# A change to a kernel

A Trainium2 kernel in raw Bass. Each change is traced through the code before it is run; then its result is given, and at the end why.

## The inputs

From the reference program:

~~~python
D_MODEL = 1024
BATCH = 1
SEQ = 256
DEPTH = 1
DEC_BATCH = 1
DEC_SEQ = 256
PAST_LEN = 128
PLE_DIM = 256
EPS = 1e-6
CONV_K = 4
SSD_HEADS = 16
SSD_HEAD_DIM = 64
SSD_INNER = SSD_HEADS * SSD_HEAD_DIM
SSD_GROUPS = 4
SSD_STATE = 128
SSD_XBC = SSD_INNER + 2 * SSD_GROUPS * SSD_STATE
SSD_CHUNK = 128
GDN_HEADS = 8
GDN_HEAD_DIM = 128
GDN_INNER = GDN_HEADS * GDN_HEAD_DIM
GDN_CHUNK = 64
PEER_HEADS = 8
PEER_KEYS = 128
PEER_EXPERTS = PEER_KEYS * PEER_KEYS
PEER_QDIM = 256
PEER_TOPK = 16
PEER_BLOCK = 128
IN_SIZES = (SSD_INNER, SSD_XBC, 2 * SSD_HEADS, 3 * GDN_INNER, GDN_INNER, 2 * GDN_HEADS, 2 * GDN_HEADS, D_MODEL, D_MODEL)
IN_COLS = sum(IN_SIZES)
IN_SPLITS = tuple(int(s) for s in np.cumsum(IN_SIZES)[:-1])
kernel_name = 'hybrid_bissd_bigdn_peer_encoder'
~~~

The reference program's inputs, by name, type and shape:

~~~text
x_prompt: float32 [1, 256, 1024]
x_sample: float32 [1, 256, 1024]
p_prompt: float32 [1, 1, 256, 256]
p_sample: float32 [1, 1, 256, 256]
norm_mix: float32 [1, 1024]
w_in: float32 [1, 1024, 9280]
ssd_conv_w: float32 [1, 4, 2048]
ssd_conv_b: float32 [1, 2048]
ssd_a_log: float32 [1, 2, 16]
ssd_dt_bias: float32 [1, 2, 16]
ssd_d: float32 [1, 16]
ssd_norm: float32 [1, 1024]
w_ssd_out: float32 [1, 1024, 1024]
gdn_conv_w: float32 [1, 4, 3072]
gdn_a_log: float32 [1, 2, 8]
gdn_dt_bias: float32 [1, 2, 8]
gdn_norm: float32 [1, 128]
w_gdn_out: float32 [1, 1024, 1024]
w_out: float32 [1, 1024, 1024]
norm_ffn: float32 [1, 1024]
peer_query: float32 [1, 1024, 2048]
peer_keys: float32 [1, 8, 2, 128, 128]
expert_u: float32 [1, 16384, 1024]
expert_v: float32 [1, 16384, 1024]
norm_ple: float32 [1, 1024]
w_ple_gate: float32 [1, 1024, 1024]
w_ple_proj: float32 [1, 256, 1024]
norm_final: float32 [1024]
~~~

## The kernel

This version passes the check below. Parts that the changes do not touch are left out, as marked.

~~~python
import collections
import numpy as np
import concourse.bass as bass
from concourse import mybir
from concourse.alu_op_type import AluOpType as ALU
ACT = mybir.ActivationFunctionType
AX = mybir.AxisListType
F32 = mybir.dt.float32
F32R = mybir.dt.float32r
U32 = mybir.dt.uint32
P = 128
SEQS = 2
L = 256
T = SEQS * L
TT = T // P
TS = L // P
D = 1024
KT = D // P
# ... lines 19 to 29 left out
DENSE = 3
TD = DENSE * P
PICK = T // P - DENSE
# ... lines 33 to 65 left out
        self.k += 1
        ins.then_inc(self.sem, 1)
        self.eng.wait_ge(self.sem, self.value())
def hold(eng, m, sem, value):
    eng.wait_ge(sem, value)
    eng.sem_inc(m.held[eng.engine], 1)
# ... lines 72 to 77 stand in the diff
        assert self.at + size <= self.end, (name, self.at + size - self.end)
        t = self.nc.alloc_sbuf_tensor_at(f"{name}_sb", shape, dt, offset=self.at)
        self.at += size
        return t
def bits32(x):
    return x.bitcast(F32)
class M:
    pass
KB = 1024
AT_XT, AT_OG, AT_CH, AT_WORK, AT_END = 57.25, 73.25, 89.25, 169.25, 222.5
AT_SCORES = 57.25
KB_DOWN = 56
KB_SELECTED = 1.5
# ... lines 91 to 96 stand in the diff
    base = nc.sbuf_base + -nc.sbuf_base % 64
    def sem(name):
        m.sems.append(nc.alloc_semaphore(name=name))
        return m.sems[-1]
    def region(start, end):
        return Region(nc, base + int(start * KB), base + int(end * KB))
    m.sem, m.region = sem, region
    m.held = {e.engine: nc.alloc_semaphore(name=n) for e, n in ((nc.scalar, "act_passed_a_wait"), (nc.gpsimd, "pool_passed_a_wait"))}
    r = region(0, AT_XT)
    m.sq = r.take("squares", [P, len(SQUARES), P])
    m.colp = r.take("column_params", [P, COLS])
    m.rowp = r.take("row_params", [P, ROWS])
    r.take("beside_256", [P, 32])
    h_at = r.at
    m.h = r.take("h", [P, TT, D])
    m.h_region = lambda: Region(nc, h_at, h_at + 16 * KB)
    rows_at = r.at
    m.nh = r.take("n_high", [P, KT, T], F32R)
    m.nl = r.take("n_low", [P, KT, T], F32R)
    m.rows = nc.alloc_sbuf_tensor_at("expert_rows_sb", [P, ROW_SLOTS, D], F32, offset=rows_at)
    m.stat = r.take("stat", [P, 3, TT])
    m.eps = r.take("eps", [P, 1])
    m.ps = nc.alloc_psum_tensor("ps", [P, 8, CW], F32)
    m.gate_pre = nc.dram_tensor("gate_pre", (SIDE, P, T), F32, kind="Internal").ap()
    m.gain_row = nc.dram_tensor("ple_gain_row", (1, D), F32, kind="Internal").ap()
    m.g_dense = nc.dram_tensor("g_dense", (PEER_K, P, TD), F32, kind="Internal").ap()
    mixer_stages(nc, m)
    expert_stages(nc, m)
    end_stage(nc, m)
def products(pe, out, stationary, moving, ready=lambda k: None):
    n = len(stationary)
    for k, ((ah, al), (bh, bl)) in enumerate(zip(stationary, moving)):
        ready(k)
        pe.matmul(out, ah, bh, start=k == 0, stop=False)
        pe.matmul(out, ah, bl, start=False, stop=False)
        last = pe.matmul(out, al, bh, start=False, stop=k == n - 1)
    return last
# ... lines 134 to 142 left out
class NormT:
    def __init__(self, nc, m, region, tag, col):
        self.nc, self.m, self.col = nc, m, col
        self.xs = region.take(f"{tag}_scaled", [P, TT, D])
# ... lines 147 to 149 left out
    def act(self, act, ready=lambda tt: None, between=lambda: None):
# ... lines 151 to 158 left out
        for kt in range(KT):
            act.wait_ge(self.turned, kt + 1)
            act.activation(m.nh[:, kt, :], m.ps[:, kt, :], ACT.Copy,
                           scale=m.colp[:, self.col + kt:self.col + kt + 1]).then_inc(self.high_done, 1)
    def dve(self, dve):
# ... lines 164 to 171 left out
        for kt in range(KT):
            dve.wait_ge(self.high_done, kt + 1)
            dve.scalar_tensor_tensor(m.nl[:, kt, :], m.ps[:, kt, :], m.colp[:, self.col + kt:self.col + kt + 1],
                                     bits32(m.nh[:, kt, :]), ALU.mult, ALU.subtract).then_inc(self.out_done, 1)
# ... lines 176 to 183 left out
class NormTiles(NormT):
    def act(self, act, ready=lambda tt: None, between=lambda: None):
# ... lines 186 to 199 left out
        for kt in range(KT):
            act.wait_ge(self.turned, kt + 1)
            act.activation(m.nh[:, kt, :], m.ps[:, kt, :], ACT.Copy,
                           scale=m.colp[:, self.col + kt:self.col + kt + 1]).then_inc(self.high_done, 1)
    def dve(self, dve, ready=lambda: None):
# ... lines 205 to 219 left out
        for kt in range(KT):
            dve.wait_ge(self.high_done, kt + 1)
            dve.scalar_tensor_tensor(m.nl[:, kt, :], m.ps[:, kt, :], m.colp[:, self.col + kt:self.col + kt + 1],
                                     bits32(m.nh[:, kt, :]), ALU.mult, ALU.subtract).then_inc(self.out_done, 1)
def mixer_stages(nc, m):
    m.xt = m.region(AT_XT, AT_OG).take("ssd_tokens", [P, TT, D])
    m.og = m.region(AT_OG, AT_CH).take("gdn_tokens", [P, TT, D])
    m.ch = m.region(AT_CH, AT_WORK).take("channels", [P, N_CONV, T])
    r = m.region(AT_END - 4.25, AT_END)
# ... lines 229 to 238 left out
def project_stage(nc, m):
    m.vt = m.ch[:, CH_X:CH_X + 8, :].rearrange("p (t a) n -> p t (a n)", t=TT)
    m.kt = m.ch[:, CH_V:CH_V + 8, :].rearrange("p (t a) n -> p t (a n)", t=TT)
    norm = NormTiles(nc, m, m.region(AT_CH, AT_WORK), "mix_norm", COL_MIX)
    x_in = [m.sem(f"tokens{tt}_loaded") for tt in range(TT)]
    eye_in, col_in, const_in = m.sem("eye_loaded"), m.sem("columns_loaded"), m.sem("constants_loaded")
    CC = 2 * P
# ... lines 246 to 254 left out
    small_r, w_r, split_r = m.region(AT_XT, AT_OG), m.region(AT_OG, AT_CH), m.region(AT_WORK, AT_END - 4.25)
# ... lines 256 to 260 left out
    small_t = small_r.take("small_t", [64, T])
    s2 = split_r.take("squares_of", [P, SQUARED, T])
    wh, wl = split_r.take("w_high", [P, 2, KT, CC], F32R), split_r.take("w_low", [P, 2, KT, CC], F32R)
    norms = split_r.take("norms_of", [P, T])
    norms_h, norms_l = (split_r.take(f"norms_{x}", [P, T], F32R) for x in ("high", "low"))
# ... lines 266 to 271 left out
    high, low = m.sem("w_high_done"), m.sem("w_low_done")
# ... lines 273 to 290 left out
    def turns_behind(t):
        for n, first in enumerate((CH_X + 6, CH_V + 6, CH_V + 14)):
# ... lines 293 to 299 left out
    def head_of(t):
        for n, c in enumerate(FIRST):
# ... lines 302 to 311 left out
    with nc.Block() as block:
        @block.sync
        def _(sp):
# ... lines 315 to 335 left out
            for c in range(3, CHUNKS):
                sp.wait_ge(low, c - 2)
                load(c)
        @block.gpsimd
        def _(pool):
# ... lines 341 to 344 left out
            for h in range(2):
                ks = slice(h * HALF, (h + 1) * HALF)
                pool.wait_ge(part_high, h + 1)
                pool.tensor_tensor(wl[:, 0, ks, :], w[:, 0, ks, :], bits32(wh[:, 0, ks, :]), ALU.subtract).then_inc(part_low, 1)
            pool.wait_ge(small_high, 1)
            pool.tensor_tensor(wsl[:, :, :], ws[:, :, :], bits32(wsh[:, :, :]), ALU.subtract).then_inc(small_low, 1)
            for c in range(1, CHUNKS):
                pool.wait_ge(high, c)
                pool.tensor_tensor(wl[:, c % 2, :, :], w[:, c % 2, :, :], bits32(wh[:, c % 2, :, :]), ALU.subtract).then_inc(low, 1)
# ... lines 354 to 357 left out
        def _(pe):
            def tile_product(t, ready=lambda k: None):
                j = (t // 2) % 2
                f = slice((t % 2) * P, (t % 2 + 1) * P)
                if t >= 2 and t % 2 == 0:
                    pe.wait_ge(low, t // 2)
                if t >= BANKS:
                    pe.wait_ge(conv, t - BANKS + 1)
                products(pe, m.ps[:, t % BANKS, :], [(wh[:, j, k, f], wl[:, j, k, f]) for k in range(KT)],
                         [(m.nh[:, k, :], m.nl[:, k, :]) for k in range(KT)], ready).then_inc(prod, 1)
# ... lines 368 to 371 left out
            def spreads(t):
                for n in spreads_behind(t):
# ... lines 374 to 380 left out
                    for last, part in enumerate((norms_h, norms_l)):
# ... lines 382 to 385 left out
            for t in range(N_CONV):
                tile_product(t, first if t == 0 else lambda k: None)
                if t == 1:
                    pe.wait_ge(small_low, 1)
                    products(pe, m.ps[0:64, 6, :], [(wsh[:, k, :], wsl[:, k, :]) for k in range(KT)],
                             [(m.nh[:, k, :], m.nl[:, k, :]) for k in range(KT)]).then_inc(small_prod, 1)
# ... lines 392 to 406 left out
                if t == DECAYS_AT:
# ... lines 408 to 410 left out
                    for n, mask in enumerate(("le", "ge", "gt", "lt")):
# ... lines 412 to 428 left out
        def _(act):
            def split(c):
                act.wait_ge(w_in[c % 2], 16 * (c // 2 + c % 2))
                act.activation(wh[:, c % 2, :, :], w[:, c % 2, :, :], ACT.Copy).then_inc(high, 1)
            def first_weights():
                for h in range(2):
                    ks = slice(h * HALF, (h + 1) * HALF)
                    act.wait_ge(part_in[h], 16)
                    act.activation(wh[:, 0, ks, :], w[:, 0, ks, :], ACT.Copy).then_inc(part_high, 1)
# ... lines 438 to 448 left out
            def copies(t):
                for g in turns_behind(t):
                    if g % 2 == 0:
                        _, out, half, tt = turn(g)
                        act.wait_ge(turned, g + 1)
                        act.activation(out[:, tt, half * CW:(half + 1) * CW], m.ps[:, 6, :], ACT.Copy).then_inc(copied[0], 1)
# ... lines 455 to 457 left out
            act.activation(wsh[:, :, :], ws[:, :, :], ACT.Copy).then_inc(small_high, 1)
            for t in range(N_CONV):
                if t:
                    copies(t - 1)
                if t == 2:
                    act.wait_ge(small_prod, 1)
                    act.activation(small_t[:, :], m.ps[0:64, 6, :], ACT.Copy).then_inc(small_staged, 1)
                if t == 3:
                    act.wait_ge(small_turned, 1)
                    act.activation(m.small[:, :, :], m.ps[:, 7, 0:TT * 64].rearrange("p (t n) -> p t n", n=64),
                                   ACT.Copy).then_inc(small_out, 1)
# ... lines 469 to 481 left out
                for n in range(2):
# ... lines 483 to 485 left out
                    if t == NORMS_AT[n] + 1:
                        act.wait_ge(inverted, n + 1)
                        act.activation(norms_h[:, :], norms[:, :], ACT.Copy).then_inc(split_h, 1)
# ... lines 489 to 495 left out
        def _(dve):
# ... lines 497 to 533 left out
            for t in range(N_CONV):
# ... lines 535 to 538 left out
                for n in range(2):
# ... lines 540 to 542 left out
                    if t == NORMS_AT[n] + 2:
                        dve.wait_ge(split_h, n + 1)
                        dve.tensor_tensor(norms_l[:, :], norms[:, :], bits32(norms_h[:, :]), ALU.subtract).then_inc(split_l, 1)
# ... lines 546 to 555 left out
                for n, (k, lo, hi) in enumerate(((0, 2, 0), (1, 1, 0), (3, 0, 1))):
# ... lines 557 to 567 left out
class SideGates:
    PER = 2
    TRIPS = 4
    def __init__(self, m, tag, first, second=None):
# ... lines 572 to 574 left out
        slots = [[x.take(f"{tag}_gate_{part}{n}", [P, KT, P], F32R) for part in ("high", "low")] for n, x in enumerate((r, second)) if x]
        self.wh, self.wl = ([slots[b % len(slots)][part] for b in range(self.PER)] for part in range(2))
        self.out = r.take(f"{tag}_gate_out", [P, T])
        self.loaded, self.high_done, self.low_done, self.filled, self.copied, self.stored = (
            m.sem(f"{tag}_gate_{x}") for x in ("loaded", "high_done", "low_done", "product", "copied", "stored"))
    def sp(self, sp, beside=lambda q: None):
# ... lines 581 to 596 left out
    def high(self, act, i, b):
# ... lines 598 to 602 left out
        act.activation(self.wh[b][:, :, :], self.w[:, :, :], ACT.Copy).then_inc(self.high_done, 1)
    def low(self, dve, i, b):
        dve.wait_ge(self.high_done, i * self.PER + (b + 1))
        dve.tensor_tensor(self.wl[b][:, :, :], self.w[:, :, :], bits32(self.wh[b][:, :, :]), ALU.subtract).then_inc(self.low_done, 1)
    def copy(self, act, i, b):
        hold(act, self.m, self.filled, i * self.PER + (b + 2))
        hold(act, self.m, self.stored, i * (16 * self.PER) + 16 * (b + 1))
        act.activation(self.out[:, :], self.m.ps[:, 7, :], ACT.Copy).then_inc(self.copied, 1)
# ... lines 611 to 621 left out
def ssd_stage(nc, m):
# ... lines 623 to 639 left out
    with nc.Block() as block:
# ... lines 641 to 644 left out
        def _(act):
            act.activation(dec_h[:, :, :], m.decay[:, :, 0:2 * SSD_H], ACT.Copy).then_inc(split_high, 1)
# ... lines 647 to 731 left out
        def _(dve):
            st = Steps(dve, dve_s)
            dve.wait_ge(split_high, 1)
            dve.tensor_tensor(dec_l[:, :, :], m.decay[:, :, 0:2 * SSD_H], bits32(dec_h[:, :, :]), ALU.subtract).then_inc(split_low, 1)
# ... lines 736 to 773 left out
def gdn_stage(nc, m):
# ... lines 775 to 788 left out
    steps, e, at, qk = (per(x, [P, 4, P]) for x in ("steps", "decay", "a_t", "qk"))
# ... lines 790 to 814 left out
    with nc.Block() as block:
        @block.sync
        def _(sp):
            sp.dma_start(halves[:, :, :], m.ins["halves"].rearrange("p (n c) -> p n c", c=P)).then_inc(halves_in, 16)
            sp.wait_ge(nought_made, 1)
            def clear(q):
                sp.dma_start(m.g_dense[q * CLEAR:(q + 1) * CLEAR].rearrange("j i t -> i j t"),
                             nought[:, :].unsqueeze(1).broadcast_to([P, CLEAR, TD])).then_inc(cleared, 16)
# ... lines 823 to 825 left out
        def _(act):
            act.sem_inc(side.copied, 1)
            with act.Fori(0, TRIPS) as i:
# ... lines 829 to 839 left out
                for u in U:
                    act.wait_ge(kq_done[u], i + 1)
                    kk = whole(u).rearrange("p (c a n) -> p c a n", c=2, a=2)
                    act.activation(both(vn[u]), kk[:, :, 1, :], ACT.Copy).then_inc(qk_copied[u], 1)
# ... lines 844 to 850 left out
                for lv in range(NL):
                    for u in U:
                        act.wait_ge(y_done[u], i * NL + (lv + 1))
                        act.activation(y[u], whole4(u)[:, 2:4, :], ACT.Copy).then_inc(y_copied[u], 1)
# ... lines 855 to 867 left out
                for u in U:
                    act.wait_ge(s_done[u], i + 1)
                    act.activation(st8[u], both(whole4(u)), ACT.Copy).then_inc(s_copied[u], 1)
# ... lines 871 to 876 left out
        def _(pool):
            with pool.Fori(0, TRIPS) as i:
# ... lines 879 to 885 left out
                def level(u, b):
                    pool.tensor_tensor(am[u], both(at[u]), pair(sq(m, f"lvl{b}")), ALU.mult).then_inc(levelled[u], 1)
# ... lines 888 to 907 left out
        def _(dve):
# ... lines 909 to 912 left out
            with dve.Fori(0, TRIPS) as i:
# ... lines 914 to 916 left out
                for u in U:
# ... lines 918 to 924 left out
                    dve.tensor_tensor(both(at[u]), both(at[u]), at[u][:, 2:4, :], ALU.add).then_inc(a_made[u], 1)
                for u in U:
                    dve.wait_ge(levelled[u], i * (NL + 1) + 1)
                    dve.tensor_tensor(invs[u][:, :, :], pair(sq(m, "eye")), am[u], ALU.subtract).then_inc(inv_done[u], 1)
                dve.wait_ge(halves_in, 16)
                for lv in range(NL):
# ... lines 931 to 933 left out
                    for u in U:
                        if u in DVE_LANES and lv < NL - 1:
                            dve.wait_ge(y_done[u], i * NL + (lv + 1))
                            dve.tensor_tensor(am[u], both(at[u]), pair(sq(m, f"lvl{LEVELS[lv + 1]}")), ALU.mult).then_inc(levelled[u], 1)
# ... lines 938 to 942 left out
                    for u in U:
                        dve.wait_ge(p_done[u], i * NL + (lv + 1))
                        dve.tensor_tensor(invs[u][:, :, :], invs[u][:, :, :], part4(u), ALU.subtract).then_inc(inv_done[u], 1)
# ... lines 946 to 971 left out
        def _(pe):
# ... lines 973 to 976 left out
            with pe.Fori(0, TRIPS) as i:
# ... lines 978 to 1022 left out
                for u in U:
# ... lines 1024 to 1027 left out
                    for n, it in enumerate(first):
# ... lines 1029 to 1031 left out
                for u in U:
                    pe.wait_ge(vn_done[u], i * 2 + 1)
                    pe.wait_ge(kd_done[u], i + 1)
                    for n, it in enumerate(first):
                        last = pe.matmul(whole4(u)[:, n, :], kd[u][:, n, :], vn[u][:, it, :], start=True, stop=True)
                    last.then_inc(s_done[u], 1)
                for u in U:
                    pe.wait_ge(s_copied[u], i + 1)
                    for n, it in enumerate(second):
# ... lines 1041 to 1045 left out
                for u in U:
# ... lines 1047 to 1049 left out
                    for n, it in enumerate(second):
# ... lines 1051 to 1059 left out
class Stream:
    def __init__(self, m, raw, split, tag, chunks, pieces=False):
        self.m, self.chunks, self.whole = m, chunks, 1 if pieces else 0
        self.w = raw.take(f"{tag}_slots", [P, 2, KT // 2, CW])
        self.wh = split.take(f"{tag}_high", [P, 2, KT // 2, CW], F32R)
        self.wl = split.take(f"{tag}_low", [P, 2, KT // 2, CW], F32R)
        self.loaded = [m.sem(f"{tag}_slot{j}_loaded") for j in range(2)]
        self.high_done, self.low_done, self.used, self.prod = (m.sem(f"{tag}_{x}") for x in ("high", "low", "first_half_used", "products"))
# ... lines 1068 to 1084 left out
    def high(self, act, n):
# ... lines 1086 to 1088 left out
        if n < self.whole:
            for k in range(KT // 2):
                act.wait_ge(self.piece_in[k], 16)
                act.activation(self.wh[:, 0, k, :], self.w[:, 0, k, :], ACT.Copy).then_inc(self.piece_high, 1)
# ... lines 1093 to 1096 left out
        act.activation(self.wh[:, j, :, :], self.w[:, j, :, :], ACT.Copy).then_inc(self.high_done, 1)
    def low_pieces(self, dve):
        for k in range(KT // 2):
            dve.wait_ge(self.piece_high, k + 1)
            dve.tensor_tensor(self.wl[:, 0, k, :], self.w[:, 0, k, :], bits32(self.wh[:, 0, k, :]), ALU.subtract).then_inc(self.piece_low, 1)
    def pool(self, pool):
        for n in range(self.whole, 2 * len(self.chunks)):
            j = n % 2
            pool.wait_ge(self.high_done, n + 1 - self.whole)
            pool.tensor_tensor(self.wl[:, j, :, :], self.w[:, j, :, :], bits32(self.wh[:, j, :, :]),
                               ALU.subtract).then_inc(self.low_done, 1)
    def act(self, act, pair, consume):
        self.high(act, 2 * pair + 2)
        consume()
        self.high(act, 2 * pair + 3)
    def pe(self, pe, pair, banks, free, x, token_major, ready=lambda kt: None):
        m = self.m
        for j in range(2):
# ... lines 1115 to 1117 left out
            for f in range(4):
# ... lines 1119 to 1121 left out
                for k in range(KT // 2):
# ... lines 1123 to 1127 left out
                    if token_major:
                        a, b = [y[:, kt, c] for y in x], [w[:, j, k, :] for w in (self.wh, self.wl)]
                    else:
                        a, b = [w[:, j, k, c] for w in (self.wh, self.wl)], [y[:, kt, :] for y in x]
                    for n, (u, v) in enumerate(((0, 0), (0, 1), (1, 0))):
# ... lines 1133 to 1139 left out
def merge_programs(m):
    G = (SSD_G, GDN_H)
    chunks = [m.ins["w_gates"][n] for n in (0, 1, 4, 5)]
    for a, name in enumerate(("w_ssd_out", "w_gdn_out")):
        for n in range(2):
            chunks.append(m.ins[name][n])
    chunks += [m.ins["w_out"][n] for n in range(2)]
    y = (m.xt, m.og)
    over = m.region(AT_XT, AT_CH)
    mh, ml = over.take("merged_high", [P, KT, T], F32R), over.take("merged_low", [P, KT, T], F32R)
    r = m.region(AT_CH, AT_END)
    yh, yl = r.take("mixer_high", [P, KT, T], F32R), r.take("mixer_low", [P, KT, T], F32R)
    mT = r.take("merged", [P, KT, T])
# ... lines 1153 to 1163 left out
    n_x = (m.nh, m.nl)
# ... lines 1165 to 1210 left out
    def scalar(act):
# ... lines 1212 to 1228 left out
        stream.high(act, 0)
        stream.high(act, 1)
# ... lines 1231 to 1239 left out
        for a in range(2):
            for kt in range(KT):
                act.wait_ge(turned, KT * a + kt + 1)
                col = COL_GDNN if a else COL_SSDN + kt
                act.activation(yh[:, kt, :], m.ps[:, kt, :], ACT.Copy, scale=m.colp[:, col:col + 1]).then_inc(t_high, 1)
            for n in range(2):
                stream.act(act, FIRST[a] + n, lambda: sigmoids(2 * a + n))
                if a:
                    for f in range(4):
                        act.wait_ge(mixed, 8 + 4 * n + f + 1)
                        act.activation(mh[:, 4 * n + f, :], mT[:, 4 * n + f, :], ACT.Copy).then_inc(m_high, 1)
        stream.act(act, OUT, lambda: None)
    def vector(dve):
# ... lines 1253 to 1283 left out
        for a in range(2):
            for kt in range(KT):
                dve.wait_ge(t_high, KT * a + kt + 1)
                col = COL_GDNN if a else COL_SSDN + kt
                dve.scalar_tensor_tensor(yl[:, kt, :], m.ps[:, kt, :], m.colp[:, col:col + 1], bits32(yh[:, kt, :]),
                                         ALU.mult, ALU.subtract).then_inc(t_out, 1)
            if a == 0:
                scale(1)
            for n in range(2):
# ... lines 1293 to 1301 left out
                if a:
                    for f in range(4):
                        dve.wait_ge(m_high, 4 * n + f + 1)
                        dve.tensor_tensor(ml[:, 4 * n + f, :], mT[:, 4 * n + f, :], bits32(mh[:, 4 * n + f, :]),
                                          ALU.subtract).then_inc(m_low, 1)
# ... lines 1307 to 1310 left out
def expert_stages(nc, m):
    g_dense = m.g_dense
    a_dense = nc.dram_tensor("a_dense", (PEER_K, P, T), F32, kind="Internal").ap()
    m.scores = m.region(AT_SCORES, AT_SCORES + 32).take("key_scores", [P, TT, NHZ, PEER_K])
    sel = m.region(AT_SCORES, AT_SCORES + KB_SELECTED)
# ... lines 1316 to 1320 left out
class FfnNorm(NormT):
    def act(self, act, merge):
# ... lines 1323 to 1329 left out
        for kt in range(KT):
            act.wait_ge(self.turned, kt + 1)
            act.activation(m.nh[:, kt, :], m.ps[:, kt, :], ACT.Copy,
                           scale=m.colp[:, self.col + kt:self.col + kt + 1]).then_inc(self.high_done, 1)
    def dve(self, dve, merge):
# ... lines 1335 to 1354 left out
        for kt in range(KT):
            dve.wait_ge(self.high_done, kt + 1)
            dve.scalar_tensor_tensor(m.nl[:, kt, :], m.ps[:, kt, :], m.colp[:, self.col + kt:self.col + kt + 1],
                                     bits32(m.nh[:, kt, :]), ALU.mult, ALU.subtract).then_inc(self.out_done, 1)
# ... lines 1359 to 1374 left out
class Query:
    def __init__(self, nc, m, merge):
        self.m, self.merge = m, merge
        weights, r = m.region(AT_SCORES + 32, AT_SCORES + 32 + 3 * 16), m.region(AT_END - KB_DOWN, AT_END)
        self.stream = Stream(m, weights, weights, "query", [m.ins["peer_query"][n] for n in range(4)])
        self.norm = FfnNorm(nc, m, m.region(AT_SCORES + 32 + 3 * 16, AT_END), "ffn_norm", COL_FFN)
        self.qT = r.take("queries", [P, NHZ, T])
# ... lines 1382 to 1399 left out
    def pe(self, pe):
# ... lines 1401 to 1403 left out
        for p in range(4):
# ... lines 1405 to 1409 left out
            self.stream.pe(pe, p, 4 * (p % 2), free, (m.nh, m.nl), False, lambda kt: p or normed(kt))
# ... lines 1411 to 1422 left out
    def act(self, act, split):
        act.wait_ge(self.merge.prod, self.merge.mixed_in)
        self.stream.high(act, 0)
        self.stream.high(act, 1)
        self.norm.act(act, self.merge)
        def copies(p):
            for f in range(4):
                g = 4 * p + f
                act.wait_ge(self.stream.prod, g + 1)
                act.activation(self.qT[:, g, :], self.m.ps[:, g % 8, :], ACT.Copy).then_inc(self.q_out, 1)
# ... lines 1433 to 1436 left out
        for g in range(4, 4 * TT):
            act.wait_ge(self.scored, g + 1)
            act.activation(self.scores_of(g), self.m.ps[:, g % 8, :], ACT.Copy).then_inc(self.out_act, 1)
# ... lines 1440 to 1447 left out
def up_stage(nc, m, g_dense, a_dense, down, opening, merge):
    RING = 4
    BLOCKS = PEER_K // RING
# ... lines 1451 to 1457 left out
    WEIGHED_AT = PEER_K - 3
    WEIGHTS_AT = PEER_K - 5
    BY_ROUND = [(tt, n * UNIT, (n + 1) * UNIT) for n in range(UNITS) for tt in range(DENSE)]
    LAST_TILES = [(tt, n * UNIT, (n + 1) * UNIT) for tt in range(DENSE, TT) for n in range(UNITS)]
    ORDER = [(0, h, h + 1) for h in range(UNIT)] + BY_ROUND[1:] + LAST_TILES
    HEADS = [(tt, h) for tt, h0, h1 in ORDER if tt < DENSE for h in range(h0, h1)]
# ... lines 1464 to 1470 stand in the diff
    best, pos, part = take("best", [P, PEER_H, TOPK]), take("pos", [P, PEER_H, TOPK], U32), take("part", [P, HK], U32)
    part_f, sums, token = take("part_f", [P, HK]), take("sums", [P, PEER_H]), take("token", [P, TT])
    chosen, at_fs = take("chosen", [P, 2, HK]), take("place", [P, DENSE + 1, HK])
    gates, place = take("gates", [P, DENSE, HK]), take("gate_at", [P, DENSE, HK], U32)
    summed = take("gates_summed", [P, DENSE, HK])
    sem = lambda name: m.sem(f"up_{name}")
    dve_s, exped, placed, maxed = (sem(x) for x in ("dve_steps", "gate_exp", "gates_placed", "best_less_max"))
    stored = [sem(f"gates_stored{tt}") for tt in range(DENSE)]
    u_in, a_stored = [sem(f"u{n}_loaded") for n in range(RING)], [sem(f"gelu{n}_stored") for n in range(RING)]
    row_laid, selected = sem("gain_row_laid"), sem("rows_selected")
    high, low, prod, gelu = sem("u_high_done"), sem("u_low_done"), sem("products"), sem("gelu_done")
# ... lines 1482 to 1484 left out
    exp_at = []
    query = Query(nc, m, merge)
    def vector(dve):
        query.dve(dve)
        st = Steps(dve, dve_s)
        split = [0, -LEAD]
# ... lines 1491 to 1497 stand in the diff
            if split[1] >= PACE and split[0] < PEER_K:
                split[1] -= PACE
                low_part()
        def top16(values, rest, v, i, us):
            st.done(dve.max(v[:, 0:8], values))
            dve.max_index(i[:, 0:8], v[:, 0:8], values)
# ... lines 1504 to 1518 left out
        for c, (tt, h0, h1) in enumerate(ORDER):
# ... lines 1520 to 1540 left out
            dve.tensor_tensor(gate, best[:, h0:h1, :], top1, ALU.subtract).then_inc(maxed, 1)
            exp_at.append(split[0])
# ... lines 1543 to 1561 left out
            st.done(dve.scalar_tensor_tensor(at_f[:, ks], at_f[:, ks], float(TD if tt < DENSE else T),
# ... lines 1563 to 1580 left out
        assert split[0] <= VALUES_AT + RING
        for n in range(split[0], PEER_K):
            low_part()
            if VALUES_AT + RING <= n < VALUES_AT + RING + DOWN_J - 1:
                opening.value_low(dve, n - VALUES_AT - RING)
            if n == PEER_K - RING:
                dve.wait_ge(low, n + 1)
# ... lines 1588 to 1591 left out
    def sync(sp):
        def load(j):
            sp.dma_start(u[:, j % RING, :, :].rearrange("p k i -> p (k i)"), eu[j]).then_inc(u_in[j % RING], 16)
        query.sp(sp)
        sp.wait_ge(query.stream.low_done, 2 * len(query.stream.chunks))
        for n in range(RING):
# ... lines 1598 to 1601 left out
        for j in range(PEER_K):
            if j + RING < PEER_K:
                sp.wait_ge(low, j + 1)
                load(j + RING)
            sp.wait_ge(gelu, j + RING + 1)
            sp.dma_start(a_dense[j], av[:, j % RING, :]).then_inc(a_stored[j % RING], 16)
# ... lines 1608 to 1610 left out
            if j == PREFETCH_AT + 2 * DOWN_J:
                for n in range(RING):
                    sp.wait_ge(a_stored[n], 16 * (3 * DOWN_J // RING + 1))
# ... lines 1614 to 1628 left out
        for n in range(RING):
            sp.wait_ge(a_stored[n], 16 * (BLOCKS + 1))
        sp.wait_ge(row_laid, 16)
    def gpsimd(pool):
        def scatter(tt, h):
# ... lines 1634 to 1636 left out
            for k in range(h * TOPK, (h + 1) * TOPK):
                at = bass.IndirectOffsetOnAxis(ap=place[:, tt, k:k + 1], axis=0)
                pool.indirect_dma_start(cells, at, summed[:, tt, k:k + 1], None).then_inc(stored[tt], 16)
        query.pool(pool)
        rounds = [(tt, h0) for tt, h0, h1 in BY_ROUND]
        for n, (tt, h) in enumerate(rounds):
# ... lines 1643 to 1646 left out
                before, h_before = rounds[n - 1]
                scatter(before, h_before + 1)
        scatter(rounds[-1][0], rounds[-1][1] + 1)
    def scalar(act):
        act.sem_inc(gelu, RING)
# ... lines 1652 to 1658 stand in the diff
                if j == max(exp_at[c] - RING, 0):
                    gate = gates_of(*ORDER[c])
                    act.wait_ge(maxed, c + 1)
                    act.activation(gate, gate, ACT.Exp).then_inc(exped, 1)
            n = j % RING
            act.wait_ge(prod, j + 1)
            act.wait_ge(a_stored[n], 16 * (j // RING + 1))
            act.activation(av[:, n, :], m.ps[:, n, :], ACT.Gelu).then_inc(gelu, 1)
            if j + RING < PEER_K:
                split(j + RING)
            if VALUES_AT <= j < VALUES_AT + DOWN_J:
                assert max(exp_at) - RING < VALUES_AT
# ... lines 1671 to 1674 left out
                for n in range(DOWN_J // 2):
                    opening.weight_high(act, (j - WEIGHTS_AT) * (DOWN_J // 2) + n)
    def tensor(pe):
        query.pe(pe)
        query.bank_free(pe, 8 + RING - 1)
        with pe.Fori(0, BLOCKS) as i:
# ... lines 1681 to 1687 stand in the diff
    def __init__(self, down, vh, vl, wh, wl, v_high, v_low, weighed, w_high, w_low):
        self.v, self.a, self.g, self.vh, self.vl, self.wh, self.wl = (
            x[:, 0, :, :] if n < 3 else x[0] for n, x in enumerate((down.v, down.a, down.g, vh, vl, wh, wl)))
        self.v_in, self.a_in, self.g_in = down.v_in[0], down.a_in[0], down.g_in[0]
        self.v_high, self.v_low, self.weighed, self.w_high, self.w_low = v_high, v_low, weighed, w_high, w_low
    def values_loaded(self, act):
        act.wait_ge(self.v_in, 16)
    def value_high(self, act, j):
        act.activation(self.vh[:, j, :], self.v[:, j, :], ACT.Copy).then_inc(self.v_high, 1)
    def weight_high(self, act, j):
        act.wait_ge(self.weighed, j + 1)
        act.activation(self.wh[:, j, :], self.a[:, j, :], ACT.Copy).then_inc(self.w_high, 1)
    def value_low(self, dve, j):
        dve.wait_ge(self.v_high, j + 1)
        dve.tensor_tensor(self.vl[:, j, :], self.v[:, j, :], bits32(self.vh[:, j, :]), ALU.subtract).then_inc(self.v_low, 1)
# ... lines 1703 to 1707 left out
    def weight_lows(self, dve):
        for j in range(DOWN_J):
            dve.wait_ge(self.w_high, j + 1)
            dve.tensor_tensor(self.wl[:, j, :], self.a[:, j, :], bits32(self.wh[:, j, :]), ALU.subtract).then_inc(self.w_low, 1)
class DownLoads:
    def __init__(self, nc, m, g_dense, a_dense):
        r = m.region(AT_END - KB_DOWN, AT_END)
        self.v = r.take("down_v", [P, 2, DOWN_J, D])
        self.a, self.g = (r.take(f"down_{x}", [P, 2, DOWN_J, TD]) for x in ("gelu", "gates"))
# ... lines 1717 to 1721 left out
    def load_gelus(self, sp, n, b):
        sp.dma_start(self.a[:, b, :, :], self.ad[:, bass.ds(n * DOWN_J, DOWN_J), 0:TD]).then_inc(self.a_in[b], 16)
# ... lines 1724 to 1726 left out
def down_stage(nc, m, down, g_dense, a_dense):
    KP = PLE // P
    JB = DOWN_J
    NB = PEER_K // JB
    BANKS = 2 * DENSE
    r = m.region(AT_SCORES + KB_SELECTED, AT_END - KB_DOWN)
    take = lambda name, shape, dt=F32: r.take(f"down_{name}", shape, dt)
    v, a, g, v_in, a_in, g_in = down.v, down.a, down.g, down.v_in, down.a_in, down.g_in
# ... lines 1735 to 1745 stand in the diff
    fin = take("final_stat", [P, 6, TT])
    o = m.region(AT_END - KB_DOWN + 32, AT_END)
    xs, sg = o.take("ple_norm_scaled", [P, 2, D]), o.take("ple_gate", [P, TT, CW])
    gain, gain_out = o.take("ple_gain", [P, D]), o.take("final_gain", [P, D])
    by_k = lambda x: x.rearrange("p j n -> p (j n)").rearrange("p (k n) -> p k n", n=CW)
    pw, pwh, pwl = [by_k(v[:, b, :, :]) for b in range(2)], [by_k(x[:, :, :]) for x in vh], [by_k(x[:, :, :]) for x in vl]
# ... lines 1752 to 1756 left out
    (bank_done, whole, sq_done, ms_done, root_done, scaled, turned, n_high, n_low, high, low, gates, gate, p_done, added, squared,
# ... lines 1758 to 1761 left out
    prod, weighed, w_high, w_low, v_high, v_low, picked_w, taken, zeroed = (
        sem(x) for x in ("products", "weighed", "w_high_done", "w_low_done", "v_high_done", "v_low_done",
# ... lines 1764 to 1773 left out
    opening = FirstBlock(down, vh, vl, wh, wl, v_high, v_low, weighed, w_high, w_low)
    merge = merge_programs(m)
    up = up_stage(nc, m, g_dense, a_dense, down, opening, merge)
    with nc.Block() as block:
        @block.sync
        def _(sp):
            merge.sync(sp)
            up.sync(sp)
            sp.wait_ge(w_low, 2 * JB)
            down.load_gelus(sp, 3, 1)
            down.load_gates(sp, 3, 1)
            sp.wait_ge(v_low, 2 * JB)
            down.load_v(sp, 3, 1)
            with sp.Fori(2, NB // 2) as i:
                for b in range(2):
                    sp.wait_ge(w_low, i * (2 * JB) + (b - 1) * JB)
                    down.load_gelus(sp, i * 2 + b, b)
                    down.load_gates(sp, i * 2 + b, b)
                    sp.wait_ge(v_low, i * (2 * JB) + (b - 1) * JB)
                    down.load_v(sp, i * 2 + b, b)
            sp.dma_start(pT[:, :, :], m.ins["p_t"].rearrange("p (k t) -> p k t", t=T)).then_inc(p_in, 16)
            sp.dma_start(wp[:, :, :, :].rearrange("p n k c -> p n (k c)"), m.ins["w_ple_proj"].rearrange("n p c -> p n c")).then_inc(p_in, 16)
            for n in range(2):
                sp.wait_ge(v_low, (NB - 1 + n) * JB)
                sp.dma_start(pw[n], m.ins["w_ple_gate"][n].rearrange("p (k n) -> p k n", n=CW)).then_inc(w_in[n], 16)
            sp.wait_ge(w_low, NB * JB)
            sp.dma_start(gain[:, :], m.gain_row.broadcast_to([P, D])).then_inc(gain_in, 16)
            sp.dma_start(gain_out[:, :], m.ins["norm_final"].broadcast_to([P, D])).then_inc(gain_in, 16)
            for x, tt in enumerate(TILE_ORDER):
# ... lines 1803 to 1808 left out
        def _(pool):
            def picks(n):
                for u in range(PICK):
                    for k in range(n * JB, (n + 1) * JB):
                        at = bass.IndirectOffsetOnAxis(ap=m.a_at[:, u, k:k + 1], axis=0)
                        pool.indirect_dma_start(picked[:, u, k:k + 1], None, gelus, at).then_inc(gelu_in[n % 2], 16)
            def rows(n):
                for u in range(PICK):
                    for q in range(JB):
                        c = (n * PICK + u) * JB + q
# ... lines 1819 to 1821 left out
                        at = bass.IndirectOffsetOnAxis(ap=m.v_row[:, u, n * JB + q:n * JB + q + 1], axis=0)
                        pool.indirect_dma_start(m.rows[:, s, :], None, experts, at).then_inc(row_in[s], 16)
# ... lines 1824 to 1838 left out
        def _(dve):
            def prepare(i, b):
# ... lines 1841 to 1844 left out
                for j in range(JB):
                    dve.tensor_tensor(a[:, b, j, :], a[:, b, j, :], g[:, b, j, :], ALU.mult).then_inc(weighed, 1)
            def split(i, b):
                n = i * 2 + b
                for j in range(JB):
                    dve.wait_ge(v_high, n * JB + (j + 1))
                    dve.tensor_tensor(vl[b][:, j, :], v[:, b, j, :], bits32(vh[b][:, j, :]), ALU.subtract).then_inc(v_low, 1)
                    dve.wait_ge(w_high, n * JB + (j + 1))
                    dve.tensor_tensor(wl[b][:, j, :], a[:, b, j, :], bits32(wh[b][:, j, :]), ALU.subtract).then_inc(w_low, 1)
            def weights(i, b):
                n = i * 2 + b
                dve.wait_ge(gelu_in[b], i * (16 * JB * PICK) + 16 * JB * PICK)
                k = bass.ds(n * JB, JB)
                dve.tensor_tensor(w4[:, b, :, :], picked[:, :, k], m.v_gate[:, :, k], ALU.mult).then_inc(picked_w, 1)
            def rows(i, b):
                n = i * 2 + b
                dve.wait_ge(picked_w, n + 1)
                for u in range(PICK):
                    for q in range(JB):
                        s, out = ((b * PICK + u) * JB + q) % ROW_SLOTS, sums(u)[q % 2]
                        dve.wait_ge(row_in[s], i * (16 * PICK) + 16 * ((b * PICK + u) * JB // ROW_SLOTS + 1))
                        dve.wait_ge(taken, n * (JB * PICK) + (u * JB + q + 1))
# ... lines 1867 to 1898 left out
            def weights_low(n):
                for k in range(PIECES):
                    dve.wait_ge(high, n * PIECES + k + 1)
                    ks = slice(k * PIECE, (k + 1) * PIECE)
                    dve.tensor_tensor(pwl[n][:, ks, :], pw[n][:, ks, :], bits32(pwh[n][:, ks, :]), ALU.subtract).then_inc(low, 1)
            def normed_low(x):
                t = slice(TILE_ORDER[x] * P, (TILE_ORDER[x] + 1) * P)
                for b in range(2):
                    dve.wait_ge(n_high, 2 * x + b + 1)
                    dve.tensor_tensor(m.nl[:, 4 * b:4 * b + 4, t], turn_bank(x, b), bits32(m.nh[:, 4 * b:4 * b + 4, t]),
                                      ALU.subtract).then_inc(n_low, 1)
# ... lines 1910 to 1970 left out
        def _(act):
# ... lines 1972 to 1974 left out
            for j in range(JB):
                act.activation(vh[1][:, j, :], v[:, 1, j, :], ACT.Copy).then_inc(v_high, 1)
                act.wait_ge(weighed, JB + j + 1)
                act.activation(wh[1][:, j, :], a[:, 1, j, :], ACT.Copy).then_inc(w_high, 1)
            with act.Fori(1, NB // 2) as i:
                for b in range(2):
                    act.wait_ge(v_in[b], i * 16 + 16)
                    act.wait_ge(prod, i * 2 + (b + 1))
                    for j in range(JB):
                        act.activation(vh[b][:, j, :], v[:, b, j, :], ACT.Copy).then_inc(v_high, 1)
                        act.wait_ge(weighed, i * (2 * JB) + (b * JB + j + 1))
                        act.activation(wh[b][:, j, :], a[:, b, j, :], ACT.Copy).then_inc(w_high, 1)
            def weights_high(n):
                act.wait_ge(w_in[n], 16)
                for k in range(0, KT, PIECE):
                    act.activation(pwh[n][:, k:k + PIECE, :], pw[n][:, k:k + PIECE, :], ACT.Copy).then_inc(high, 1)
# ... lines 1991 to 1995 left out
            def normed_high(x):
                act.wait_ge(turned, x + 1)
                t = slice(TILE_ORDER[x] * P, (TILE_ORDER[x] + 1) * P)
                for b in range(2):
                    act.activation(m.nh[:, 4 * b:4 * b + 4, t], turn_bank(x, b), ACT.Copy).then_inc(n_high, 1)
# ... lines 2001 to 2044 left out
        def _(pe):
# ... lines 2046 to 2051 left out
            def three(b, j, q, start=False, stop=False):
                t, c = tile(q)
                pe.matmul(m.ps[:, q, :], wh[b][:, j, t], vh[b][:, j, c], start=start, stop=False)
                pe.matmul(m.ps[:, q, :], wh[b][:, j, t], vl[b][:, j, c], start=False, stop=False)
                return pe.matmul(m.ps[:, q, :], wl[b][:, j, t], vh[b][:, j, c], start=False, stop=stop)
            def block_products(i, b, stop=False):
                n = i * 2 + b
                pe.wait_ge(v_low, n * JB + JB)
                pe.wait_ge(w_low, n * JB + JB)
                for q in range(BANKS):
                    for j in range(JB):
                        last = three(b, j, q, stop=stop and j == JB - 1)
                last.then_inc(prod, 1)
            for j in range(JB):
# ... lines 2066 to 2082 left out
            def gate_product(g, c=slice(0, CW), part=0):
                n, x = divmod(g, TT)
                t = slice(TILE_ORDER[x] * P, (TILE_ORDER[x] + 1) * P)
                if n == 0:
                    pe.wait_ge(n_low, 2 * x + 2)
                else:
                    pe.wait_ge(gate, x + 1)
                if x == 0:
                    pe.wait_ge(low, (n + 1) * PIECES)
                products(pe, m.ps[:, gate_bank(0 if part else x), c], [(m.nh[:, k, t], m.nl[:, k, t]) for k in range(KT)],
                         [(pwh[n][:, k, c], pwl[n][:, k, c]) for k in range(KT)]).then_inc(gates, 1)
            def projections(n):
                for x, tt in enumerate(TILE_ORDER):
# ... lines 2096 to 2102 left out
            pe.wait_ge(v_low, NB * JB)
            pe.wait_ge(w_low, NB * JB)
            for q in range(BANKS):
                for j in range(JB):
                    last = three(1, j, q, stop=j == JB - 1)
# ... lines 2108 to 2125 left out
def layouts(**a):
# ... lines 2127 to 2129 left out
    cols = lambda v: v.reshape(-1, P).T
    w = f["w_in"][0]
    at = np.cumsum([0, 1024, 2048, 32, 3072, 1024, 16, 16, 1024, 1024])
    part = lambda n: w[:, at[n]:at[n + 1]]
# ... lines 2134 to 2146 left out
    d = {
        "x_prompt": f["x_prompt"], "x_sample": f["x_sample"],
        "p_t": np.concatenate([f["p_prompt"][0, 0], f["p_sample"][0, 0]], axis=0).T.reshape(PLE // P, P, T).transpose(1, 0, 2)
# ... lines 2150 to 2174 left out
~~~

## The check

Each version is built for the chip and then run in the instruction-level simulator with its race detector on. The run must end, and the outputs must be finite and agree with the reference within bounds. A version can fail by a data race, a semaphore race, a deadlock, NaN or inf, wrong values, a read of memory that it has not written, or a refusal by the build. The simulator fills memory that was never written with NaN and refuses most reads of bytes that still belong to an earlier tile.

## Change 1, to the kernel above

~~~diff
--- before.py
+++ after.py
@@ -72,6 +72,8 @@
 class Region:
     def __init__(self, nc, start, end):
         self.nc, self.at, self.end = nc, start, end
+    def beside(self, remainder, of):
+        self.at += (remainder - self.at) % of
     def take(self, name, shape, dt=F32):
         size = 4 * int(np.prod(shape[1:]))
         size += -size % 32
@@ -91,6 +93,8 @@
 DOWN_J = 4
 ROW_SLOTS = 2 * DOWN_J
 SIDE = 2 * KT
+U_REMAINDERS = (128, 160, 192, 0)
+W_STEPS = (TD + 4, TD + 2)
 def build(nc, ins, outs):
     m = M()
     m.ins, m.outs, m.sems = ins, outs, []
@@ -1464,7 +1468,13 @@
     PLACED = {head: n + 1 for n, head in enumerate(HEADS)}
     r = m.region(AT_SCORES + 32, AT_END - KB_DOWN)
     take = lambda name, shape, dt=F32: r.take(f"up_{name}", shape, dt)
-    u, uh, ul = take("u", [P, RING, KT, P]), take("u_high", [P, RING, KT, P], F32R), take("u_low", [P, RING, KT, P], F32R)
+    u = take("u", [P, RING, KT, P])
+    uh, ul = [], []
+    for n, remainder in enumerate(U_REMAINDERS):
+        for x, name in ((uh, "high"), (ul, "low")):
+            r.beside(remainder, 256)
+            x.append(take(f"u_{name}{n}", [P, KT, P], F32R))
+    r.beside(0, 32)
     av = take("gelu", [P, RING, T])
     spare = take("spare", [P, NHZ * PEER_K])
     top_v, top_i, top_f = take("top_v", [P, NHZ, TOPK]), take("top_i", [P, NHZ, TOPK], U32), take("top_f", [P, NHZ, TOPK])
@@ -1491,7 +1501,7 @@
         def low_part():
             j, n = split[0], split[0] % RING
             dve.wait_ge(high, j + 1)
-            dve.tensor_tensor(ul[:, n, :, :], u[:, n, :, :], bits32(uh[:, n, :, :]), ALU.subtract).then_inc(low, 1)
+            dve.tensor_tensor(ul[n][:, :, :], u[:, n, :, :], bits32(uh[n][:, :, :]), ALU.subtract).then_inc(low, 1)
             split[0] += 1
         def spent(us):
             split[1] += us
@@ -1652,7 +1662,7 @@
         def split(j):
             n = j % RING
             act.wait_ge(u_in[n], 16 * (j // RING + 1))
-            act.activation(uh[:, n, :, :], u[:, n, :, :], ACT.Copy).then_inc(high, 1)
+            act.activation(uh[n][:, :, :], u[:, n, :, :], ACT.Copy).then_inc(high, 1)
         query.act(act, split)
         for j in range(PEER_K):
             for c in range(len(ORDER)):
@@ -1681,7 +1691,7 @@
             for n in range(RING):
                 pe.wait_ge(low, i * RING + (n + 1))
                 pe.wait_ge(gelu, i * RING + (n + 1))
-                products(pe, m.ps[:, n, :], [(uh[:, n, k, :], ul[:, n, k, :]) for k in range(KT)],
+                products(pe, m.ps[:, n, :], [(uh[n][:, k, :], ul[n][:, k, :]) for k in range(KT)],
                          [(m.nh[:, k, :], m.nl[:, k, :]) for k in range(KT)]).then_inc(prod, 1)
     return UpStage(vector, sync, gpsimd, scalar, tensor, gelu, prod, a_stored, stored, 16 * (BLOCKS + 1), selected, UNITS)
 class FirstBlock:
@@ -1735,11 +1745,11 @@
     vh, vl, wh, wl = ([None, None] for _ in range(4))
     for b in range(2):
         vh[b], vl[b] = (take(f"v{b}_{x}", [P, JB, D], F32R) for x in ("high", "low"))
-    wh[1], wl[1] = (take(f"w1_{x}", [P, JB, TD], F32R) for x in ("high", "low"))
+    wh[1], wl[1] = (take(f"w1_{x}", [P, JB, W_STEPS[1]], F32R)[:, :, 0:TD] for x in ("high", "low"))
     picked, w4 = take("picked_gelu", [P, PICK, HK]), take("picked_weights", [P, 2, PICK, JB])
     r = m.region(AT_SCORES + 80, AT_END - KB_DOWN)
     wp = take("w_ple_proj", [P, 2, KP, CW])
-    wh[0], wl[0] = (take(f"w0_{x}", [P, JB, TD], F32R) for x in ("high", "low"))
+    wh[0], wl[0] = (take(f"w0_{x}", [P, JB, W_STEPS[0]], F32R)[:, :, 0:TD] for x in ("high", "low"))
     pT, odd = take("p_t", [P, KP, T]), take("odd_rows_sum", [P, PICK, D])
     sums = lambda u: (m.h[:, DENSE + u, :], odd[:, u, :])
     m.sems += v_in + a_in + g_in
~~~

### Trace

1. Diff in order.
- `Region.beside` moves `at` up to a given remainder.
- `U_REMAINDERS` and `W_STEPS` = (388, 386) are added.
- In `up_stage`, the single `uh` and `ul` tensors become four each, interleaved and padded. `av`, `spare`, `top_*`, `best` and the later tensors follow them.
- DVE `low_part`, ACT `split` and the PE products index `uh[n]` and `ul[n]`; semaphores `high`, `low`, `prod`, `gelu` keep their counts.
- In `down_stage`, `wh` and `wl` get row steps of 386 (b=1) and 388 (b=0), sliced back to 384 columns.

2. Do the split operands still match? `act.activation(uh[n][:, :, :], u[:, n, :, :], ACT.Copy)` is [128, 8, 128] on both sides. `low_part` writes `ul[n]` from `u[:, n]` and `bits32(uh[n])`, also [128, 8, 128]. PE takes `uh[n][:, k, :]`, 128×128, stationary, against a moving [128, 512]. For j=0, 60 and 127 the slot n is 0, 0 and 3 in all three places. `split(j + RING)` comes after `act.wait_ge(prod, j + 1)`, so slot n is free when it is rewritten. The renaming is consistent.

3. Padding, in bytes. `u` starts at `region(AT_SCORES + 32, ...)`, base + 89.25 KiB, which is base modulo 256. `u` is 4·8·128·4 = 16384 B, so the remainder stays at base's. Write b for base mod 256; it is one of 0, 64, 128, 192, because `base` is rounded to 64. The pads are:
- `uh[0]`: (128 − b) mod 256; `ul[0]`: 0, since each tensor is 4096 B.
- `uh[1]`: 32, `uh[2]`: 32, `uh[3]`: 64, and their lows 0.
- `beside(0, 32)`: 0.
The total pad is 256, 192, 128 or 320 for those four values of b. It is never zero; the least is 128 B.

4. Does the up region still hold? Its size is 77.25 KiB = 79104 B. With `NHZ` taken as 16 and `HK` as 128, from 8 heads and top 16: 16384 + 32768 + `av` 8192 + `spare` 8192 + three `top_*` 3072 + `best`, `pos`, `part`, `part_f` 2048 + `sums`, `token` 64 + `chosen` 1024 + `place` 2048 + `gates`, `gate_at`, `gates_summed` 4608 = 78400. Adding 320 gives 78720, leaving 384 B. The lines left out after it might take more, but no printed line does. The `assert` in `take` is therefore not shown to fire.

5. Does the down region hold? The first part starts at 58.75 KiB: four 16 KiB value tensors reach 122.75, and two `w1` tensors of 4·386·4 = 6176 B reach 134.81. `picked` and `w4` add 544 B, so it ends below 137.25, where the second part starts. The second part is `wp` 8192, two of 4·388·4 = 6208, `pT` 4096, `odd` 4096 and `fin` 96, or 28896 B of 29.25 KiB = 29952. It fits by the visible takes.

6. Do any up tensors that are still live share bytes with the opening's tensors, which `FirstBlock` fills during the up stage? `FirstBlock` takes `x[0]` of `vh, vl, wh, wl`. `vh[0]` and `vl[0]` span 58.75 to 90.75 KiB. `vl[0]` meets the first 1.5 KiB of `u`, and neither was moved, so that overlap keeps its old position.

7. `wh[0]` starts after `wp`: 137.25 + 8 = 145.25 KiB. `av` is [P, 4, 512] F32, 8192 B. Before the change it ran from 89.25 + 48 = 137.25 to exactly 145.25, over `wp` alone, and `wh[0]` began at the byte after it, over `spare`. Now `av` runs from 137.25 KiB + pad to 145.25 KiB + pad. The last 128 to 320 B of `av[:, 3, :]` are therefore the first bytes of `wh[0][:, 0, :]`. With a pad of 256, tokens 448 to 511 of slot 3 lie on columns 0 to 63 of row 0.

8. Are both in use together? `WEIGHTS_AT = PEER_K - 5` = 123. The call is `opening.weight_high(act, (j - WEIGHTS_AT) * (DOWN_J // 2) + n)`, so trip j=123 writes rows 0 and 1, and the next trip rows 2 and 3. On that same trip, j % 4 = 3, ACT has just written `av[:, 3, :]` with Gelu and incremented `gelu`. SP then issues `sp.dma_start(a_dense[j], av[:, j % RING, :]).then_inc(a_stored[j % RING], 16)`, which reads slot 3.

9. Does a wait put that DMA's read before the write of row 0? ACT's wait on trip 123 is `act.wait_ge(a_stored[n], 16 * (j // RING + 1))`, 16·31. SP's closing wait of 16·(BLOCKS + 1) = 16·33 after 32 stores per slot shows one initial 16, so 16·31 covers stores through j=119, not 123. The next wait for slot 3 comes at j=127. Before the write of row 0 stand the wait on `u_in[3]` in `split(127)`, for a load that SP issues before the store of j=123, and `act.wait_ge(self.weighed, j + 1)`, DVE's multiplication in `down.a`; the lines that increment it are left out, but its operands are loads into `down.a` and `down.g`, not the slot-3 store. The Trainium skill's DMA page says only the full semaphore increment shows that a DMA is done. So ACT's write of `wh[0][:, 0, 0:64]` is not ordered with the read of `av[:, 3, 448:512]` by the store of j=123.

10. The other direction: on trip 127, `act.activation(av[:, n, :], m.ps[:, n, :], ACT.Gelu)` writes all of slot 3, after row 0 was produced. `weight_lows` on DVE reads `self.wh[:, 0, :]` after `w_high` reaches 1, and ACT's trip 127 does not wait for `w_low`. That is a second unordered pair. PE's first block then multiplies with a row 0 whose first columns hold Gelu outputs of j=127, a value fault that holds on any schedule.

11. Remaining places. `spare`, `top_*` and `best` move up by the same pad, toward `wl[0]`, which ends 128 B later than before. They are selection scratch, and DVE itself writes `wl[0]` at the end. The stepped `wh`/`wl` slices give PE unit-step columns within a row, and the row steps 1552 and 1544 B are multiples of 4. Nothing new comes from these.

12. Ranking. The shared bytes exist for every possible base. The earliest meeting is the store of j=123 against ACT's first `weight_high`, an unordered read and write that a race detector should report. Wrong values come behind it, and a space refusal is only possible through unseen takes. The forecast is a data race in SBUF.

Verdict before the run: it fails with a data race (chance of passing: 4 in 100).

### Result

The version failed with a data race.

~~~text
RaceCondition: Single-core race (core 0)
WRITE(down_w0_high_sb_5318) without proper synchronization with prior op READ(up_gelu_sb_5348) that updates up_gelu3_stored to 512, but this WRITE only waited on up_gelu3_stored >= 496 since its last clear or decrement (5 increments before that are not counted). The prior op is SDMA packets on HWDGE queue of SP (qSPDynamicHW) engines 0,1,2,3,4,5,6,7,8,9,10,11,12,13,14,15 (#380 on engine 0).
Prior Instruction I-5970 :  SP DMACopy wait:S[up_gelu_done]>=128 out=[dt.float32@a_dense_set+8060928:[[512, 128], [1, 512]]] in=[dt.float32@up_gelu_sb_5348_set+1536:[[2048, 128], [1, 512]]] queue=qSPDynamicHW mode=Copy oob_is_err=True cce_op=AluOpType.bypass single_packet=False ant_dge_precooked=True  update:S[up_gelu3_stored]+=16
Current Instruction I-11939 : ACT Activation wait:S[down_weighed]>=1 out=[dt.float32r@down_w0_high_sb_5318_set:[[1552, 128], [1, 384]]] in=[dt.float32@down_gelu_sb_5307_set:[[3072, 128], [1, 384]], 0, 1, 0] func=ActivationFunctionType.Copy  update:S[down_w_high_done]++1
~~~

## Trying a fix

Steps 7 to 9 found it: ACT's write of `down_w0_high` is I-11939, SP's read of `up_gelu` slot 3 is I-5970, and 512 against 496 is the missing store. Starting the second down part 512 B later clears every possible pad, up to 320 B.

~~~diff
--- before.py
+++ after.py
@@ -1748,5 +1748,5 @@
     wh[1], wl[1] = (take(f"w1_{x}", [P, JB, W_STEPS[1]], F32R)[:, :, 0:TD] for x in ("high", "low"))
     picked, w4 = take("picked_gelu", [P, PICK, HK]), take("picked_weights", [P, 2, PICK, JB])
-    r = m.region(AT_SCORES + 80, AT_END - KB_DOWN)
+    r = m.region(AT_SCORES + 80.5, AT_END - KB_DOWN)
     wp = take("w_ple_proj", [P, 2, KP, CW])
     wh[0], wl[0] = (take(f"w0_{x}", [P, JB, W_STEPS[0]], F32R)[:, :, 0:TD] for x in ("high", "low"))
~~~

`wh[0]` now starts at 145.75 KiB, while `av` ends at most at 145.5625 KiB, so neither direction of the overlap remains. The remainders modulo 256 stay. The visible takes need 28896 B of the 29440 B left, so an unseen take above 544 B would be refused. `wl[0]` now reaches over `part`, likely scratch of DVE alone, and `odd` moves over gate buffers it already met. A pass is likely. Chance of passing: 84 in 100.

The patched version passed the check.

The run confirms that the version builds, so the unseen takes need no more than the spare 544 B, and the check found no race and no value out of bounds in it; it was not run on a chip. The patch cures the fault by separating the bytes and adds no wait. It keeps the whole change and gives up 512 B of the second part. That `part` is scratch of DVE alone was a guess at left-out lines.

## Why change 1 failed

The Trainium skill's page "DMA: Bandwidth & Descriptors" decides it: only the full semaphore increment shows that a DMA's data has moved, so a wait for the store before says nothing of this one. Before the change no such wait was needed, because `wh[0]` began at the byte after `av`. A chip can be harmed: the store may send split weights to `a_dense` (not run).

The trace in hindsight. Steps 3 and 7 to 9 decided it, and they hold.

Step 10 overreaches: "a value fault that holds on any schedule". PE needs `w_low` before its first block, and the trace names no wait ordering that with ACT's Gelu of j=127; lines of that block are left out, so it is not shown that PE reads row 0 only after it is overwritten. The true claim is a possible wrong value, not run. The "second unordered pair" is not shown either: where DVE calls `weight_lows` is left out, and ACT's Gelu of j=127 comes behind DVE's last `low` through `prod`. In the patched version the two tensors share no bytes, so neither pair can arise.

Step 8's guard is left out, but its trip stands: `down_weighed>=1` is `weight_high` of row 0, which the printed index gives only at j=123. Step 4's space doubt is settled: the patched version, with the same up region, built and ran.

To carry over. When padding is inserted before a tensor in one hand-placed region, recompute where it and the tensors after it lie against tensors of any other region overlaid on the same bytes. Where bytes are newly shared, check that every access through one tensor, by a DMA or by an engine, is ordered with the conflicting accesses through the other and that no value still needed is overwritten; otherwise keep the bytes apart.
